# HGRN2 head: spacer instructions ahead of the predicated score copies and the Pool gate work; decode attention: position of the PE wait on the exponentials

A Trainium2 kernel in raw Bass, reviewed for correctness before it was run.

## The reference

~~~python
import math
import jax, jax.numpy as jnp
from jax import lax
import numpy as np
D_MODEL = 1024
BATCH = 1
SEQ = 512
DEPTH = 1
DEC_BATCH = 8
DEC_SEQ = 4
PAST_LEN = 2048
PAGE_SIZE = 128
D_MIX = D_MODEL
D_HGRN = D_MIX // 2
H_HGRN = 4
DK_HGRN = D_HGRN // H_HGRN
DV_HGRN = D_HGRN // H_HGRN
D_FOX = D_MIX - D_HGRN
H_FOX = 8
DH_FOX = D_FOX // H_FOX
D_FF = 2816
CHUNK_HGRN = 64
Q_BLOCK = 128
EPS = 1e-6
TINY = 1e-30
NEG = -1e30
D_IN = 4 * D_HGRN + 3 * D_FOX + H_FOX
kernel_name = 'hymba_hgrn2_fox_macaron_step'
def rmsnorm(x, g):
    xf = x.astype(jnp.float32)
    y = xf * lax.rsqrt(jnp.mean(xf * xf, axis=-1, keepdims=True) + EPS)
    return (y * g.astype(jnp.float32)).astype(x.dtype)
def headnorm(o, gain):
    h, d = o.shape[-2], o.shape[-1]
    y = o * lax.rsqrt(jnp.mean(o * o, axis=-1, keepdims=True) + EPS)
    y = y * gain.astype(jnp.float32).reshape(h, d)
    return y.reshape(o.shape[:-2] + (h * d,))
def swiglu(h, w_in, w_out):
    a, b = jnp.split(h @ w_in, 2, axis=-1)
    return (jax.nn.silu(a) * b) @ w_out
def hgrn_lower_bounds(lb_param):
    p = jax.nn.softmax(lb_param.astype(jnp.float32), axis=0)
    return jnp.cumsum(p, axis=0) - p[0]
def hgrn2(a_q, a_f, a_i, a_g, lb, gain, state0):
    bn, t_len, _ = a_q.shape
    f32 = jnp.float32
    f_gate = lb + (1.0 - lb) * jax.nn.sigmoid(a_f.astype(f32))
    logf = jnp.log(jnp.maximum(f_gate, TINY))
    k = 1.0 - f_gate
    q = a_q.astype(f32)
    v = a_i.astype(f32)
    c = math.gcd(t_len, CHUNK_HGRN)
    n = t_len // c
    def chunks(a):
        return a.reshape(bn, n, c, H_HGRN, a.shape[-1] // H_HGRN).transpose(1, 0, 3, 2, 4)
    qc, kc, lfc, vc = chunks(q), chunks(k), chunks(logf), chunks(v)
    causal = jnp.tril(jnp.ones((c, c), dtype=bool))[:, :, None]
    def step(s_prev, inp):
        qb, kb, lfb, vb = inp
        a_cum = jnp.cumsum(lfb, axis=2)
        diff = a_cum[:, :, :, None, :] - a_cum[:, :, None, :, :]
        decay = jnp.where(causal, jnp.exp(jnp.where(causal, diff, 0.0)), 0.0)
        scores = jnp.einsum('bhtd,bhsd,bhtsd->bhts', qb, kb, decay)
        o = jnp.einsum('bhts,bhsv->bhtv', scores, vb) + jnp.einsum('bhtd,bhdv->bhtv', qb * jnp.exp(a_cum), s_prev)
        a_last = a_cum[:, :, -1:, :]
        s_new = jnp.exp(a_last[:, :, 0, :])[..., None] * s_prev + jnp.einsum('bhsd,bhsv->bhdv', kb * jnp.exp(a_last - a_cum), vb)
        return s_new, o
    s_fin, oc = lax.scan(step, state0.astype(f32), (qc, kc, lfc, vc))
    o = oc.transpose(1, 0, 3, 2, 4).reshape(bn, t_len, H_HGRN, DV_HGRN)
    o = headnorm(o, gain) * jax.nn.silu(a_g.astype(f32))
    return o.astype(a_q.dtype), s_fin.astype(state0.dtype)
def fox_prompt(q, k, v, logf):
    bn, t_len = q.shape[0], q.shape[1]
    f32 = jnp.float32
    scale = DH_FOX ** -0.5
    qf, kf, vf = q.astype(f32) * scale, k.astype(f32), v.astype(f32)
    cum = jnp.cumsum(logf, axis=1).transpose(0, 2, 1)
    nb = t_len // Q_BLOCK
    qb = qf.reshape(bn, nb, Q_BLOCK, H_FOX, DH_FOX).transpose(1, 0, 2, 3, 4)
    cb = cum.reshape(bn, H_FOX, nb, Q_BLOCK).transpose(2, 0, 1, 3)
    pos_q = jnp.arange(t_len).reshape(nb, Q_BLOCK)
    pos_k = jnp.arange(t_len)
    def block(args):
        qi, ci, pq = args
        s = jnp.einsum('bqhd,bkhd->bhqk', qi, kf) + ci[..., None] - cum[:, :, None, :]
        s = jnp.where(pq[:, None] >= pos_k[None, :], s, NEG)
        p = jax.nn.softmax(s, axis=-1)
        return jnp.einsum('bhqk,bkhd->bqhd', p, vf)
    o = lax.map(block, (qb, cb, pos_q))
    return o.transpose(1, 0, 2, 3, 4).reshape(bn, t_len, H_FOX, DH_FOX)
def fox_decode(q, k, v, logf, k_past, v_past, logf_past):
    f32 = jnp.float32
    t_len = q.shape[1]
    p_len = k_past.shape[1]
    scale = DH_FOX ** -0.5
    qf = q.astype(f32) * scale
    lfp = logf_past.astype(f32)
    suffix = (lax.cumsum(lfp, axis=1, reverse=True) - lfp).transpose(0, 2, 1)
    cq = jnp.cumsum(logf, axis=1).transpose(0, 2, 1)
    s_past = jnp.einsum('bqhd,bkhd->bhqk', qf, k_past.astype(f32)) + cq[..., None] + suffix[:, :, None, :]
    s_new = jnp.einsum('bqhd,bkhd->bhqk', qf, k.astype(f32)) + cq[..., :, None] - cq[..., None, :]
    causal = jnp.tril(jnp.ones((t_len, t_len), dtype=bool))
    s_new = jnp.where(causal, s_new, NEG)
    p = jax.nn.softmax(jnp.concatenate([s_past, s_new], axis=-1), axis=-1)
    o = jnp.einsum('bhqk,bkhd->bqhd', p[..., :p_len], v_past.astype(f32))
    return o + jnp.einsum('bhqk,bkhd->bqhd', p[..., p_len:], v.astype(f32))
def token_mix(h, w_in, f_bias, lb, hgrn_gain, fox_gain, w_out, state0, attend):
    bn, t_len, _ = h.shape
    p = h @ w_in
    cuts = [D_HGRN, 2 * D_HGRN, 3 * D_HGRN, 4 * D_HGRN, 4 * D_HGRN + D_FOX, 4 * D_HGRN + 2 * D_FOX, 4 * D_HGRN + 3 * D_FOX]
    a_q, a_f, a_i, a_g, f_q, f_k, f_v, f_f = jnp.split(p, cuts, axis=-1)
    o_a, s_fin = hgrn2(a_q, a_f, a_i, a_g, lb, hgrn_gain, state0)
    q = f_q.reshape(bn, t_len, H_FOX, DH_FOX)
    k = f_k.reshape(bn, t_len, H_FOX, DH_FOX)
    v = f_v.reshape(bn, t_len, H_FOX, DH_FOX)
    logf = jax.nn.log_sigmoid(f_f.astype(jnp.float32) + f_bias.astype(jnp.float32))
    o_f = headnorm(attend(q, k, v, logf), fox_gain).astype(h.dtype)
    out = jnp.concatenate([o_a, o_f], axis=-1) @ w_out
    return out, k, v, logf, s_fin
def setup_inputs(seed: int = 0) -> dict:
    key = jax.random.key(seed)
    ks = jax.random.split(key, 24)
    n_pages = PAST_LEN // PAGE_SIZE
    n_used = DEC_BATCH * n_pages
    n_pool = n_used + max(1, n_used // 4)
    nrm = jax.random.normal
    f32 = jnp.float32
    page_table = jax.random.permutation(ks[0], n_pool)[:n_used].reshape(DEC_BATCH, n_pages).astype(jnp.int32)
    return {
        'x_prompt': nrm(ks[1], (BATCH, SEQ, D_MODEL), f32),
        'x_sample': nrm(ks[2], (DEC_BATCH, DEC_SEQ, D_MODEL), f32),
        'cache_k': nrm(ks[3], (DEPTH, n_pool, PAGE_SIZE, H_FOX, DH_FOX), f32),
        'cache_v': nrm(ks[4], (DEPTH, n_pool, PAGE_SIZE, H_FOX, DH_FOX), f32),
        'cache_logf': jax.nn.log_sigmoid(3.0 + nrm(ks[5], (DEPTH, n_pool, PAGE_SIZE, H_FOX), f32)),
        'state_hgrn': 0.5 * nrm(ks[6], (DEPTH, DEC_BATCH, H_HGRN, DK_HGRN, DV_HGRN), f32),
        'page_table': page_table,
        'norm_ffn1': 1.0 + 0.02 * nrm(ks[7], (DEPTH, D_MODEL), f32),
        'ffn1_w_in': nrm(ks[8], (DEPTH, D_MODEL, 2 * D_FF), f32) * D_MODEL ** -0.5,
        'ffn1_w_out': nrm(ks[9], (DEPTH, D_FF, D_MODEL), f32) * D_FF ** -0.5,
        'norm_mix': 1.0 + 0.02 * nrm(ks[10], (DEPTH, D_MODEL), f32),
        'w_in_mix': nrm(ks[11], (DEPTH, D_MODEL, D_IN), f32) * D_MODEL ** -0.5,
        'hgrn_lb': nrm(ks[12], (DEPTH, D_HGRN), f32),
        'fox_f_bias': 3.0 + 0.5 * nrm(ks[13], (DEPTH, H_FOX), f32),
        'hgrn_out_gain': 1.0 + 0.02 * nrm(ks[14], (DEPTH, D_HGRN), f32),
        'fox_out_gain': 1.0 + 0.02 * nrm(ks[15], (DEPTH, D_FOX), f32),
        'w_out_mix': nrm(ks[16], (DEPTH, D_MIX, D_MODEL), f32) * D_MIX ** -0.5,
        'norm_ffn2': 1.0 + 0.02 * nrm(ks[17], (DEPTH, D_MODEL), f32),
        'ffn2_w_in': nrm(ks[18], (DEPTH, D_MODEL, 2 * D_FF), f32) * D_MODEL ** -0.5,
        'ffn2_w_out': nrm(ks[19], (DEPTH, D_FF, D_MODEL), f32) * D_FF ** -0.5,
        'norm_final': 1.0 + 0.02 * nrm(ks[20], (D_MODEL,), f32),
    }
def reference(x_prompt, x_sample, cache_k, cache_v, cache_logf, state_hgrn, page_table,
              norm_ffn1, ffn1_w_in, ffn1_w_out, norm_mix, w_in_mix, hgrn_lb, fox_f_bias,
              hgrn_out_gain, fox_out_gain, w_out_mix, norm_ffn2, ffn2_w_in, ffn2_w_out, norm_final):
    lbs = hgrn_lower_bounds(hgrn_lb)
    db = x_sample.shape[0]
    def sample_attend(l):
        k_past = cache_k[l, page_table].reshape(db, -1, H_FOX, DH_FOX)
        v_past = cache_v[l, page_table].reshape(db, -1, H_FOX, DH_FOX)
        lf_past = cache_logf[l, page_table].reshape(db, -1, H_FOX)
        return lambda q, k, v, lf: fox_decode(q, k, v, lf, k_past, v_past, lf_past)
    def run(x, state0_of, attend_of):
        ks, vs, lfs, ss = [], [], [], []
        for l in range(DEPTH):
            x = x + 0.5 * swiglu(rmsnorm(x, norm_ffn1[l]), ffn1_w_in[l], ffn1_w_out[l])
            m, k, v, lf, s_fin = token_mix(rmsnorm(x, norm_mix[l]), w_in_mix[l], fox_f_bias[l], lbs[l],
                                           hgrn_out_gain[l], fox_out_gain[l], w_out_mix[l],
                                           state0_of(l), attend_of(l))
            x = x + m
            x = x + 0.5 * swiglu(rmsnorm(x, norm_ffn2[l]), ffn2_w_in[l], ffn2_w_out[l])
            ks.append(k)
            vs.append(v)
            lfs.append(lf)
            ss.append(s_fin)
        return rmsnorm(x, norm_final), jnp.stack(ks), jnp.stack(vs), jnp.stack(lfs), jnp.stack(ss)
    zero_state = jnp.zeros((x_prompt.shape[0], H_HGRN, DK_HGRN, DV_HGRN), state_hgrn.dtype)
    y_prompt, new_k_prompt, new_v_prompt, new_logf_prompt, new_hgrn_prompt = run(
        x_prompt, lambda l: zero_state, lambda l: fox_prompt)
    y_sample, new_k_sample, new_v_sample, new_logf_sample, new_hgrn_sample = run(
        x_sample, lambda l: state_hgrn[l], sample_attend)
    return (y_prompt, y_sample, new_k_prompt, new_v_prompt, new_logf_prompt, new_hgrn_prompt,
            new_k_sample, new_v_sample, new_logf_sample, new_hgrn_sample)
_drawn_inputs = setup_inputs
def setup_inputs(seed=0):
    import zlib
    import numpy as np
    out = dict(_drawn_inputs(seed))
    spreads = {}
    factors = {'norm_ffn1': 4.959,
     'hgrn_out_gain': 8.0,
     'fox_out_gain': 5.144,
     'norm_ffn2': 8.0,
     'norm_final': 2.963}
    for name, (base, spread) in spreads.items():
        noise = np.random.default_rng([zlib.crc32(name.encode()), seed]).standard_normal(out[name].shape)
        drawn = base * np.exp(spread * noise) if base else spread * noise
        out[name] = __import__('jax').numpy.asarray(drawn.astype(out[name].dtype))
    for name, factor in factors.items():
        out[name] = (out[name] * factor).astype(out[name].dtype)
    return out
~~~

## The kernel before

This version passed the check below.

Parts that the change does not touch are left out, as marked.

~~~python
from contextlib import ExitStack
import numpy as np
import concourse.bass as bass
from concourse import mybir
F32 = mybir.dt.float32
F32R = mybir.dt.float32r
I32 = mybir.dt.int32
U8 = mybir.dt.uint8
ACT = mybir.ActivationFunctionType
ALU = mybir.AluOpType
AX_X = mybir.AxisListType.X
ds = bass.ds
P = 128
EPS = 1e-6
TINY = 1e-30
NEG = -1e30
D = 1024
SEQ = 512
DB, DS_ = 8, 4
NS = DB * DS_
T = SEQ + NS
HALF = T // 2
TT = SEQ // P
D_FF = 2816
KD = D // P
KF = D_FF // P
CHUNKS = (12, 10)
H_HG, H_FX, DH = 4, 8, 64
D_HG = D_FX = 512
D_IN = 4 * D_HG + 3 * D_FX + H_FX
MIX_TILES = (4 * D_HG + 3 * D_FX) // P
PAGES, PAGE, N_POOL = 16, 128, 160
PAST = PAGES * PAGE
UC = 2 * P
SLOT = max(CHUNKS) * UC
SCALE = DH ** -0.5
assert sum(CHUNKS) == KF and all(c % 2 == 0 for c in CHUNKS) and SEQ % P == 0
def build(nc, io):
    y_prompt, y_sample, k_prompt, v_prompt, lf_prompt, s_prompt, k_sample, v_sample, lf_sample, s_sample = io["outs"]
    ctx = ExitStack()
    with ctx:
        ROW = 4 * T
# ... lines 43 to 45 left out
        RING = T0 + 4 * ROW
        C0 = RING + 6 * 4 * SLOT
        END = nc.sbuf_usable_end
# ... lines 49 to 78 left out
        SUMSQ_AT = top[0]
        sumsq = const("sumsq", [P, T])
        SQ_AT = top[0]
# ... lines 82 to 91 left out
        ps = ctx.enter_context(nc.psum_tensor("ps", [P, 8, 512], F32))
        def sem(name):
            return ctx.enter_context(nc.semaphore(name))
# ... lines 95 to 126 left out
        P_FFN = [0, 24]
        IN_A, OUT_A = CHUNKS[0] // 2, KD // 4
        IN_B, OUT_B = CHUNKS[1] // 2, KD // 4
        P_MIX_IN = IN_A + OUT_A + IN_B + OUT_B
        MIX_PAIRS = MIX_TILES // 4
        P_MIX_OUT = P_MIX_IN + MIX_PAIRS
        P_FFN[1] = P_MIX_OUT + KD // 4
        N_CONST_LOADS = 11
        N_TOK = [P] * TT + [NS]
# ... lines 136 to 141 left out
        SS = unit_psum(1, 1)
        block = ctx.enter_context(nc.Block())
        T_Q, T_F, T_I, T_G, T_FQ, T_FK, T_FV = (4 * n for n in range(7))
        LEVELS = (6, 5, 4, 3, 2, 1, 0)
        DIAG = len(LEVELS)
# ... lines 147 to 183 left out
        cum_d = nc.dram_tensor("cum_scratch", (2, H_FX, SEQ), F32, kind="Internal").ap()
# ... lines 185 to 347 left out
        def mid_vector(dve):
            dve.wait_ge(ff_ready, 1)
            dve.wait_ge(gains_landed, 16 * N_CONST_LOADS)
            nc.vector.tensor_scalar(fx_z[:, :], ffT[:, :], f_bias[:, 0:1], None, ALU.add).then_inc(fx_step, 1)
            dve.wait_ge(fx_step, 1)
            nc.vector.tensor_scalar(fx_t[:, :], fx_z[:, :], -1.0, None, ALU.mult).then_inc(fx_step, 1)
            dve.wait_ge(fx_step, 2)
            nc.vector.tensor_tensor(fx_t[:, :], fx_t[:, :], fx_z[:, :], ALU.min).then_inc(fx_step, 1)
# ... lines 356 to 370 left out
            nc.vector.tensor_tensor_scan(fx_cum[:, :], fx_reset[:, :], fx_lf[:, :], 0.0, ALU.mult,
                                         ALU.add).then_inc(fx_step, 1)
            dve.wait_ge(fx_step, 7)
            nc.vector.tensor_scalar(fx_ncum[:, :], fx_cum[:, :], -1.0, None, ALU.mult).then_inc(fx_step, 1)
            dve.wait_ge(lft_done, 1)
            nc.vector.tensor_copy(lf_nat[:, 0:TT, :], ps[:, 6, 0:TT * H_FX].rearrange("p (i h) -> p i h", h=H_FX))
# ... lines 377 to 381 left out
            def maxima(h, j):
                for t in range(TT):
                    dve.wait_ge(fs_done, h * TT + (t + 1))
                    tile = ps[:, t, t * P:(t + 1) * P]
                    nc.vector.tensor_tensor(tile, tile, neg_mask[:, :], ALU.add).then_inc(fs_masked, 1)
                    dve.wait_ge(fs_masked, h * (2 * TT) + (2 * t + 1))
                    nc.vector.tensor_reduce(fx_max[:, j, t:t + 1], ps[:, t, 0:(t + 1) * P], AX_X, ALU.max)\
# ... lines 389 to 392 left out
            def normalise(h, j):
                for t in range(TT):
# ... lines 395 to 397 left out
                    row = prob[j][:, t, 0:(t + 1) * P]
                    nc.vector.tensor_scalar(row, row, fx_inv[:, j, t:t + 1], None, ALU.mult).then_inc(fs_prob, 1)
            def copy_out(h, j, i):
                dve.wait_ge(fo_done, h + 1)
# ... lines 402 to 443 left out
        def mix_prologue(dve):
# ... lines 445 to 463 left out
            dve.wait_ge(lb_step, 5)
            nc.vector.tensor_scalar(one_lb[:, :], lb[:, :], -1.0, 1.0, ALU.mult, ALU.add).then_inc(lb_step, 1)
        def make_mix_consts(pool):
            nc.gpsimd.iota(tok_t[:, :], pattern=[[0, TT], [1, P]], base=0, channel_multiplier=0).then_inc(iota_done, 1)
# ... lines 468 to 492 left out
            nc.gpsimd.affine_select(two_heads[:, :].rearrange("p (a c) -> p a c", c=DH), ones[:, :].rearrange(
                "p (a c) -> p a c", c=DH), pattern=[[-DH, 2], [0, DH]], compare_op=ALU.is_ge, fill=0.0, base=0,
                channel_multiplier=1).then_inc(const_done, 1)
            nc.gpsimd.affine_select(d_later[:, :], ones[:, :], pattern=[[-1, P]], compare_op=ALU.is_ge, fill=0.0,
                                    base=0, channel_multiplier=1).then_inc(const_done, 1)
            nc.gpsimd.affine_select(d_sel[:, :], d_sel[:, :], pattern=[[-H_FX, DS_]], compare_op=ALU.is_ge, fill=0.0,
# ... lines 499 to 517 left out
        NL = len(LEVELS)
        S_LEVELS = [n for n, level in enumerate(LEVELS) if 2 ** (level + 1) <= DS_]
        h_act = Steps("hg_act", "exp_neg_f exp_neg_g stage_i ln_f ln_small exp_end exp_cum v_nat v_nat_s exp0 exp1 exp2 "
                      "k_nat k_nat_s exp3 exp4 exp5 exp6 out out_s ln_ms root out_hi")
        h_dve = Steps("hg_dve", "one_plus sigma f k log_f cum dend dend_s d0q d0k recip_g " +
                      " ".join((f"d{n + 1}q d{n + 1}k " if n + 1 < NL else "") + f"m{n}q m{n}k" +
                               (f" p{n - 1}" if n else "") + (" state0 state1 state2 state3" if n == 4 else "")
                               for n in range(NL)) +
                      f" p{NL - 1} p_diag ps0 ps1 ps2 snew ms r2 r3 r4 y y2 out_lo")
        h_pe = Steps("hg_pe", "it diag lv0 lv1 kt lv2 lv3 state lv4 lv5 lv6 lvs sstate out out_s ss")
        h_pool = Steps("hg_pool", "clip_f clip_small one_plus_g k_end q_cum v_wide sdec silu_g sq")
# ... lines 529 to 531 left out
        h_c1 = buf("h_c1", [P, T])
        h_c2 = buf("h_c2", [P, T])
        h_A = buf("h_cum", [P, T])
        h_ex = [buf(f"h_ex{n}", [P, T]) for n in range(2)]
        h_qk = [buf(f"h_qk{n}", [P, T]) for n in range(2)]
        h_eA = buf("h_exp_cum", [P, T])
        h_qA = buf("h_q_cum", [P, T])
        h_kE = buf("h_k_end", [P, T])
        h_i = buf("h_values", [P, T])
        h_g = buf("h_gate", [P, T])
        h_o = buf("h_out", [P, T])
        h_ms = buf("h_ms", [P, T])
        h_r = buf("h_r", [P, T])
        h_v = buf("h_v_nat", [P, TT + 1, P])
        h_kn = buf("h_k_nat", [P, TT + 1, P])
        h_sc = buf("h_scores", [P, SEQ])
        h_scs = buf("h_scores_s", [NS, NS])
        h_S = buf("h_states", [P, TT, P])
        h_S0 = buf("h_states_in", [P, DB, P])
        h_Sn = buf("h_states_out", [P, DB, P])
        h_vw = buf("h_v_wide", [NS, DB, P])
        bmask = const("bmask", [NS, DB])
        sc_zero, bmask_step = sem("sc_zero"), sem("bmask_step")
        S0_landed, S_stored, Sn_stored = sem("S0_landed"), sem("S_stored"), sem("Sn_stored")
        def mid2_sync(sp):
            sp.wait_ge(fo_copied, H_FX)
            sp.wait_ge(v_stored, 16 * (TT + 1))
            sp.wait_ge(lf_stored, 32)
            def load_states(h):
                sp.dma_start(h_S0[:, :, :], io["state_hgrn"][0].rearrange("b h k v -> k h b v")[:, ds(h, 1), :, :]
                             .rearrange("k o b v -> k (o b) v")).then_inc(S0_landed, 16)
            def store_states(h):
                sp.wait_ge(h_dve.sem, h_dve.after("state3", h))
                sp.dma_start(s_prompt[0, 0, ds(h, 1)].rearrange("o k v -> k (o v)"), h_S[:, TT - 1, :]).then_inc(S_stored, 16)
                sp.wait_ge(h_dve.sem, h_dve.after("snew", h))
                sp.dma_start(s_sample[0].rearrange("b h k v -> k h b v")[:, ds(h, 1), :, :]
                             .rearrange("k o b v -> k (o b) v"), h_Sn[:, :, :]).then_inc(Sn_stored, 16)
            load_states(0)
            store_states(0)
            with sp.Fori(1, H_HG) as i:
                sp.wait_ge(h_pe.sem, h_pe.after("out_s", i - 1))
                sp.wait_ge(h_pool.sem, h_pool.after("sdec", i - 1))
                load_states(i)
# ... lines 575 to 655 left out
        def mid2_scalar(act):
            def head(i, first=False):
                def go(out, src, func, **kw):
                    nc.scalar.activation(out, src, func, **kw).then_inc(h_act.sem, 1)
                if first:
# ... lines 661 to 693 left out
                act.wait_ge(h_dve.sem, h_dve.after("ms", i))
                go(h_r[:, :], h_ms[:, :], ACT.Ln)
                act.wait_ge(h_act.sem, h_act.after("ln_ms", i))
                go(h_r[:, :], h_r[:, :], ACT.Exp, scale=-0.5)
                act.wait_ge(h_dve.sem, h_dve.after("y2", i))
                go(o_hi[:, ds(i, 1), :].rearrange("p o t -> p (o t)"), h_o[:, :], ACT.Copy)
            head(0, first=True)
            with act.Fori(1, H_HG) as i:
                head(i)
            mid3_scalar(act)
        def mid2_vector(dve):
            def blocks(t, level, c):
                m = 2 ** level
                v = t[:, 0:c].rearrange("p (b h m) -> p b h m", h=2, m=m)
                return v[:, :, 0, :], v[:, :, 1, :], v[:, :, 0, m - 1:m].to_broadcast([P, c // (2 * m), m])
            dve.wait_ge(fo_done, H_FX)
            nc.vector.memset(h_sc[:, :], 0.0).then_inc(sc_zero, 1)
            nc.vector.memset(h_scs[:, :], 0.0).then_inc(sc_zero, 1)
            dve.wait_ge(sc_zero, 2)
            def head(i, first=False):
# ... lines 714 to 721 left out
                act_done("exp_neg_f")
                nc.vector.tensor_scalar(h_f[:, :], h_f[:, :], 1.0, None, ALU.add).then_inc(h_dve.sem, 1)
                own("one_plus")
                nc.vector.reciprocal(h_f[:, :], h_f[:, :]).then_inc(h_dve.sem, 1)
                own("sigma")
                nc.vector.tensor_scalar(h_f[:, :], h_f[:, :], one_lb[:, ds(i, 1)], lb[:, ds(i, 1)], ALU.mult,
                                        ALU.add).then_inc(h_dve.sem, 1)
                own("f")
                nc.vector.tensor_scalar(h_k[:, :], h_f[:, :], -1.0, 1.0, ALU.mult, ALU.add).then_inc(h_dve.sem, 1)
                act_done("ln_small")
                nc.vector.tensor_tensor(h_c1[:, :], h_c1[:, :], h_c2[:, :], ALU.add).then_inc(h_dve.sem, 1)
                own("log_f")
                nc.vector.tensor_tensor_scan(h_A[:, :], hg_reset[:, :], h_c1[:, :], 0.0, ALU.mult,
                                             ALU.add).then_inc(h_dve.sem, 1)
                own("cum")
                def diffs(n):
                    c = SEQ if LEVELS[n] > 1 else T
                    a_k, a_q, a_r = blocks(h_A, LEVELS[n], c)
                    d_k, d_q, _ = blocks(h_ex[n % 2], LEVELS[n], c)
                    nc.vector.tensor_tensor(d_q, a_q, a_r, ALU.subtract).then_inc(h_dve.sem, 1)
                    nc.vector.tensor_tensor(d_k, a_r, a_k, ALU.subtract).then_inc(h_dve.sem, 1)
                def decayed(n):
                    c = SEQ if LEVELS[n] > 1 else T
                    act_done(f"exp{n}")
                    if n >= 2:
                        pe_done(f"lv{n - 2}")
                    e_k, e_q, _ = blocks(h_ex[n % 2], LEVELS[n], c)
                    k, _, _ = blocks(h_k, LEVELS[n], c)
                    _, q, _ = blocks(mix_tile(T_Q, i), LEVELS[n], c)
                    o_k, o_q, _ = blocks(h_qk[n % 2], LEVELS[n], c)
                    nc.vector.tensor_tensor(o_q, q, e_q, ALU.mult).then_inc(h_dve.sem, 1)
                    nc.vector.tensor_tensor(o_k, k, e_k, ALU.mult).then_inc(h_dve.sem, 1)
                def pick(n):
                    pe_done(f"lv{n}")
                    if n:
                        own(f"p{n - 1}")
                    nc.vector.copy_predicated(h_sc[:, :], hg_mask[:, n, :], ps[:, n % 2, :]).then_inc(h_dve.sem, 1)
                end = h_A[:, P - 1:SEQ:P].rearrange("p (c o) -> p c o", o=1)
                ends = h_A[:, SEQ + DS_ - 1:T:DS_].rearrange("p (c o) -> p c o", o=1)
                nc.vector.tensor_tensor(h_c1[:, 0:SEQ].rearrange("p (c t) -> p c t", t=P), end.to_broadcast([P, TT, P]),
                                        h_A[:, 0:SEQ].rearrange("p (c t) -> p c t", t=P), ALU.subtract).then_inc(h_dve.sem, 1)
                nc.vector.tensor_tensor(h_c1[:, SEQ:T].rearrange("p (c t) -> p c t", t=DS_),
                                        ends.to_broadcast([P, DB, DS_]),
                                        h_A[:, SEQ:T].rearrange("p (c t) -> p c t", t=DS_), ALU.subtract).then_inc(h_dve.sem, 1)
                diffs(0)
                pool_done("one_plus_g")
                nc.vector.reciprocal(h_g[:, :], h_g[:, :]).then_inc(h_dve.sem, 1)
                for n in range(NL):
                    if n + 1 < NL:
                        if n:
                            own(f"m{n - 1}k")
                        diffs(n + 1)
                    decayed(n)
                    if n:
                        pick(n - 1)
                    if n == 4:
                        pe_done("state")
                        act_done("exp_cum")
                        if not first:
                            dve.wait_ge(S_stored, i * 16)
                        for c in range(TT):
                            new = ps[:, 5, c * P:(c + 1) * P]
                            if c == 0:
                                nc.vector.tensor_copy(h_S[:, 0, :], new).then_inc(h_dve.sem, 1)
                                continue
                            own(f"state{c - 1}")
                            nc.vector.scalar_tensor_tensor(h_S[:, c, :], h_S[:, c - 1, :],
                                                           h_eA[:, c * P + P - 1:c * P + P], new, ALU.mult,
                                                           ALU.add).then_inc(h_dve.sem, 1)
                pick(NL - 1)
                pe_done("diag")
                own(f"p{NL - 1}")
                nc.vector.copy_predicated(h_sc[:, :], hg_mask[:, DIAG, :], ps[:, 2, :]).then_inc(h_dve.sem, 1)
                pe_done("lvs")
                for m, n in enumerate(S_LEVELS + [DIAG]):
                    if m:
                        own(f"ps{m - 1}")
                    nc.vector.copy_predicated(h_scs[:, :], hg_mask[0:NS, n, 0:NS], ps[0:NS, 7, m * NS:(m + 1) * NS])\
                        .then_inc(h_dve.sem, 1)
                pe_done("sstate")
                pool_done("sdec")
                flat = h_Sn[:, :, :].rearrange("p b v -> p (b v)")
                nc.vector.tensor_tensor(flat, flat, ps[:, 3:5, :].rearrange("p b c -> p (b c)"), ALU.add)\
                    .then_inc(h_dve.sem, 1)
                pe_done("ss")
                nc.vector.tensor_scalar(halves(h_ms[:, :]), ps[:, 0:2, 0:HALF], 1.0 / P, EPS, ALU.mult, ALU.add)\
                    .then_inc(h_dve.sem, 1)
                act_done("root")
                nc.vector.tensor_tensor(h_c2[:, :], h_r[:, :], h_r[:, :], ALU.mult).then_inc(h_dve.sem, 1)
                own("r2")
                nc.vector.scalar_tensor_tensor(h_c2[:, :], h_c2[:, :], -0.5, h_ms[:, :], ALU.mult, ALU.mult)\
                    .then_inc(h_dve.sem, 1)
                own("r3")
                nc.vector.scalar_tensor_tensor(h_r[:, :], h_c2[:, :], 1.5, h_r[:, :], ALU.add, ALU.mult)\
                    .then_inc(h_dve.sem, 1)
                own("r4")
                pool_done("sq")
                nc.vector.scalar_tensor_tensor(h_o[:, :], h_o[:, :], hg_gain[:, ds(i, 1)], h_r[:, :], ALU.mult, ALU.mult)\
                    .then_inc(h_dve.sem, 1)
                own("y")
                nc.vector.tensor_tensor(h_o[:, :], h_o[:, :], h_g[:, :], ALU.mult).then_inc(h_dve.sem, 1)
                act_done("out_hi")
                nc.vector.tensor_tensor(o_lo[:, ds(i, 1), :].rearrange("p o t -> p (o t)"), h_o[:, :],
                                        o_hi[:, ds(i, 1), :].rearrange("p o t -> p (o t)").bitcast(F32),
                                        ALU.subtract).then_inc(h_dve.sem, 1)
            head(0, first=True)
            with dve.Fori(1, H_HG) as i:
                head(i)
            mid3_vector(dve)
        def mid2_gpsimd(pool):
            def head(i, first=False):
                def go(op):
                    op.then_inc(h_pool.sem, 1)
                def dve_done(step, turn=i):
                    pool.wait_ge(h_dve.sem, h_dve.after(step, turn))
                dve_done("f")
                go(nc.gpsimd.tensor_scalar(h_c1[:, :], h_f[:, :], 2.0 ** -60, None, ALU.max))
                go(nc.gpsimd.tensor_scalar(h_c2[:, :], h_f[:, :], 2.0 ** -60, TINY, ALU.min, ALU.max))
                pool.wait_ge(h_act.sem, h_act.after("exp_neg_g", i))
                go(nc.gpsimd.tensor_scalar(h_g[:, :], h_g[:, :], 1.0, None, ALU.add))
                pool.wait_ge(h_act.sem, h_act.after("exp_end", i))
                go(nc.gpsimd.tensor_tensor(h_kE[:, :], h_k[:, :], h_c1[:, :], ALU.mult))
                pool.wait_ge(h_act.sem, h_act.after("exp_cum", i))
                go(nc.gpsimd.tensor_tensor(h_qA[:, :], mix_tile(T_Q, i), h_eA[:, :], ALU.mult))
                pool.wait_ge(h_act.sem, h_act.after("v_nat_s", i))
                go(nc.gpsimd.tensor_tensor(h_vw[:, :, :], h_v[0:NS, TT:TT + 1, :].to_broadcast([NS, DB, P]),
                                           bmask[:, :].rearrange("t (b o) -> t b o", o=1).to_broadcast([NS, DB, P]), ALU.mult))
                pool.wait_ge(S0_landed, i * 16 + 16)
                if not first:
                    pool.wait_ge(Sn_stored, i * 16)
                dec = h_eA[:, SEQ + DS_ - 1:T:DS_].rearrange("p (b o) -> p b o", o=1).to_broadcast([P, DB, P])
                go(nc.gpsimd.tensor_tensor(h_Sn[:, :, :], h_S0[:, :, :], dec, ALU.mult))
                dve_done("recip_g")
                go(nc.gpsimd.tensor_tensor(h_g[:, :], h_g[:, :], mix_tile(T_G, i), ALU.mult))
                pool.wait_ge(h_act.sem, h_act.after("out_s", i))
                go(nc.gpsimd.tensor_tensor(h_ms[:, :], h_o[:, :], h_o[:, :], ALU.mult))
            head(0, first=True)
            with pool.Fori(1, H_HG) as i:
                head(i)
            mid3_gpsimd(pool)
        NR = DS_ * H_FX
        NB2 = 2 * NR
        GR = 4
        N_GR = PAGES // GR
        NJ = D_FX // P
        ITEMS = N_GR * NJ
        V_FIRST = 6
        V_AFTER = {n: [] for n in range(ITEMS)}
# ... lines 870 to 873 left out
        SCORES_AT = {6: 0, 10: 1, 14: 2}
# ... lines 875 to 917 left out
        suf_d = nc.dram_tensor("suffix_scratch", (DB * PAGES, H_FX, PAGE), F32, kind="Internal").ap()
# ... lines 919 to 936 left out
        N_SC = N_GR + 1
        def mid3_sync(sp):
# ... lines 939 to 941 left out
            def page_loads(b, g, cache, dst, landed):
                for m in range(GR):
                    page = sp.value_load(page_row[0:1, ds(b * PAGES + (g * GR + m), 1)], min_val=0, max_val=N_POOL - 1)
                    sp.dma_start(dst[g % 2][:, m, :], cache[0, ds(page, 1)].rearrange("o s h d -> (o s) (h d)"))\
                        .then_inc(landed[g % 2], 16)
            def keys(b, g, free=None):
                if free is not None:
                    sp.wait_ge(kT_done, free)
                page_loads(b, g, io["cache_k"], d_k, dk_landed)
            def values(b, g, free=None):
                if free is not None:
                    sp.wait_ge(vl_done, free)
                page_loads(b, g, io["cache_v"], d_v, dv_landed)
            def suffix(b, free=None):
                if free is not None:
                    sp.wait_ge(s1_done, free)
# ... lines 958 to 998 left out
        def new_rows_vector(dve):
            nc.vector.tensor_copy(d_e8[:, :].rearrange("k (t h) -> k t h", h=H_FX),
                                  ident[0:H_FX, 0:H_FX].rearrange("k (o h) -> k o h", o=1).to_broadcast([H_FX, DS_, H_FX]))\
                .then_inc(dc_step, 1)
            nc.vector.tensor_reduce(d_hm[:, :], ident[0:NR, 0:NR].rearrange("p (t h) -> p h t", h=H_FX), AX_X,
                                    ALU.add).then_inc(dc_step, 1)
            nc.vector.memset(d_nb[:, :], NEG).then_inc(dc_step, 1)
            dve.wait_ge(dvn_hi, 1)
# ... lines 1007 to 1012 left out
            def each(t):
                return t[:, :].rearrange("p (o s) -> p o s", o=1).to_broadcast([NR, DB, DS_])
            nc.vector.tensor_tensor(d_cqx[:, :, :], own, each(d_sel), ALU.mult).then_inc(dc_step, 1)
            nc.vector.tensor_tensor(d_nb[:, :].rearrange("p (b c) -> p b c", b=DB)[:, :, 0:DS_], each(d_causal), own,
                                    ALU.subtract).then_inc(dc_step, 1)
            dve.wait_ge(dc_step, 6)
            nc.vector.tensor_reduce(d_cq[:, :], d_cqx[:, :, :], AX_X, ALU.add).then_inc(dc_step, 1)
        def new_rows_scalar(act):
            act.wait_ge(v_copied, TT + 1)
            nc.scalar.activation(d_vnh[:, :], v_nat[0:NS, TT, :], ACT.Copy).then_inc(dvn_hi, 1)
        def mid3_tensor(pe):
            def items(b):
                return b * ITEMS
            def keysT(b, n):
                g, j = divmod(n, NJ)
                if j == 0:
                    pe.wait_ge(dk_landed[g % 2], b * (2 * GR * 16) + (g // 2 + 1) * GR * 16)
                if not (isinstance(b, int) and b == 0 and n < 4):
                    pe.wait_ge(kl_done, items(b) + (n - 3))
                for m in range(GR):
                    mm = pe.transpose(ps[:, j, m * PAGE:(m + 1) * PAGE], d_k[g % 2][:, m, j * P:(j + 1) * P], ident[:, :])
                mm.then_inc(kT_done, 1)
            def qk(b, n):
                g, j = divmod(n, NJ)
                if n == 0:
                    pe.wait_ge(ql_done, b * 2 + 2)
                if j == 0 and not (isinstance(b, int) and b == 0 and g < 2):
                    last = {0: 0, 1: -1, 2: 1, 3: 2}[g]
                    pe.wait_ge(s1_done, b * N_SC + last)
                    pe.wait_ge(sx_done, b * N_SC + last)
                    if g == 1:
                        pe.wait_ge(ptl_done, b * 2)
                pe.wait_ge(kl_done, items(b) + (n + 1))
                q = d_q[:, j * NB2:(j + 1) * NB2]
                pe.matmul(ps[0:NB2, 4 + g % 2, :], q, d_kh[:, j, :], start=(j == 0), stop=False, skip_group_check=True)
                pe.matmul(ps[0:NR, 4 + g % 2, :], q[:, 0:NR], d_kl[:, j, :], start=False, stop=(j == NJ - 1),
                          skip_group_check=True).then_inc(qk_done, 1)
            def new_keys(b):
                pe.wait_ge(s1_done, b * N_SC + 3)
                pe.wait_ge(sx_done, b * N_SC + 3)
                for j in range(NJ):
                    q = d_q[:, j * NB2:(j + 1) * NB2]
                    pe.matmul(ps[0:NB2, 4, 0:NS], q, d_knh[:, j, :], start=(j == 0), stop=False, skip_group_check=True)
                    mm = pe.matmul(ps[0:NR, 4, 0:NS], q[:, 0:NR], d_knl[:, j, :], start=False, stop=(j == NJ - 1),
                                   skip_group_check=True)
                mm.then_inc(new_done, 1)
            def probsT(b):
                pe.wait_ge(dexp_done, b + 1)
                for m in range(PAGES):
                    pe.transpose(ps[:, 7, m * NR:(m + 1) * NR], d_s[:, m * PAGE:(m + 1) * PAGE], ident[0:NR, 0:NR])
                pe.transpose(ps[0:NS, 5, 0:NR], d_s[:, PAST:PAST + NS], ident[0:NR, 0:NR]).then_inc(pT_done, 1)
            def pv(b, m):
                if m == 0:
                    pe.wait_ge(ptl_done, b * 2 + 2)
                    if not (isinstance(b, int) and b == 0):
                        pe.wait_ge(o_step, b * 3)
                    pe.wait_ge(vl_done, b * PAGES + 1)
                elif m < PAGES:
                    pe.wait_ge(vl_done, b * PAGES + (m + 1))
                hi, lo, p = (d_vh[:, m % 4, :], d_vl[:, m % 4, :], d_pT[:, m, :]) if m < PAGES else \
                    (d_vnh[:, :], d_vnl[:, :], d_pTn[:, :])
                pe.matmul(ps[0:NB2, 6, :], p, hi, start=(m == 0), stop=False, skip_group_check=True)
                pe.matmul(ps[0:NR, 6, :], p[:, 0:NR], lo, start=False, stop=(m == PAGES), skip_group_check=True)\
                    .then_inc(pv_done, 1)
            def turn(b, with_keys=True, with_values=True):
                for n in range(ITEMS):
                    if with_keys:
                        keysT(b, n)
                        if n >= 2:
                            qk(b, n - 2)
                    if with_values:
                        if n == 3:
                            probsT(b - 1)
                        for m in V_AFTER[n]:
                            pv(b - 1, m)
                if with_keys:
                    qk(b, ITEMS - 2)
                    qk(b, ITEMS - 1)
                    new_keys(b)
                if with_values:
                    pv(b - 1, PAGES)
            pe.wait_ge(lf_scan, H_FX)
            pe.matmul(ps[:, 7, 0:H_FX], d_later[:, :], d_tot[:, :], start=True, stop=True).then_inc(tot_done, 1)
            pe.wait_ge(dkn_lo, 1)
            turn(0, with_values=False)
            with pe.Fori(1, DB) as b:
                turn(b)
            turn(DB, with_keys=False)
            pe.wait_ge(o_step, 3 * DB)
            for b in range(DB):
                mm = pe.transpose(ps[0:DH, 4, b * NR:(b + 1) * NR], d_od[:, b, :], ident[0:NR, 0:NR])
# ... lines 1104 to 1114 left out
        def mid3_scalar(act):
            act.wait_ge(h_dve.sem, h_dve.after("out_lo", H_HG - 1))
            nc.scalar.activation(d_knh[:, :, :], pT[:, T_FK:T_FK + NJ, SEQ:T], ACT.Copy).then_inc(dkn_hi, 1)
            act.wait_ge(dq_zero, 1)
            def turn(b, with_keys=True, with_values=True):
                if with_keys:
                    if not (isinstance(b, int) and b == 0):
                        act.wait_ge(new_done, b)
                    for p in range(2):
# ... lines 1124 to 1127 left out
                for n in range(ITEMS):
                    if with_keys:
                        act.wait_ge(kT_done, b * ITEMS + (n + 1))
                        if not (isinstance(b, int) and b == 0 and n < 4):
                            act.wait_ge(qk_done, b * ITEMS + (n - 3))
                        nc.scalar.activation(d_kh[:, n % NJ, :], ps[:, n % NJ, :], ACT.Copy).then_inc(kh_done, 1)
                    if with_values:
                        if n == 1:
                            act.wait_ge(dmx_done, (b - 1) * 2 + 2)
                            nc.scalar.activation(d_s[:, :], d_s[:, :], ACT.Exp, bias=d_small[:, 1:2],
                                                 accum_out=d_small[:, 2:3]).then_inc(dexp_done, 1)
                        if n == V_FIRST - 1:
                            act.wait_ge(pT_done, b)
# ... lines 1141 to 1182 left out
        def mid3_vector(dve):
# ... lines 1184 to 1194 left out
            nc.vector.tensor_tensor(d_inc[:, :, :], d_tot[:, :].rearrange("p (h o) -> p h o", o=1)
                                    .to_broadcast([P, H_FX, PAGE]), d_inc[:, :, :], ALU.subtract).then_inc(suf_ready, 1)
            dve.wait_ge(dkn_hi, 1)
            nc.vector.tensor_tensor(d_knl[:, :, :], pT[:, T_FK:T_FK + NJ, SEQ:T], d_knh[:, :, :].bitcast(F32),
                                    ALU.subtract).then_inc(dkn_lo, 1)
            def add_scores(b, g):
# ... lines 1201 to 1208 left out
                else:
                    dve.wait_ge(new_done, b + 1)
                    src, dst, bias = ps[0:NR, 4, 0:NS], d_s[:, PAST:PAST + NS], d_nb[:, ds(b * NS, NS)]
                nc.vector.scalar_tensor_tensor(dst, src, d_cq[:, ds(b, 1)], bias, ALU.add, ALU.add).then_inc(s1_done, 1)
            def turn(b, with_keys=True, with_values=True):
                if with_values:
                    dve.wait_ge(s2_done, b * N_SC)
                    nc.vector.tensor_reduce(d_small[:, 0:1], d_s[:, :], AX_X, ALU.max).then_inc(dmx_done, 1)
                    dve.wait_ge(dmx_done, b * 2 - 1)
                    nc.vector.tensor_scalar(d_small[:, 1:2], d_small[:, 0:1], -1.0, None, ALU.mult).then_inc(dmx_done, 1)
                if with_keys:
                    dve.wait_ge(qh_done, b * 2 + 2)
# ... lines 1221 to 1227 left out
                for n in range(ITEMS):
# ... lines 1229 to 1232 left out
                    if with_values:
                        if n == 3:
                            dve.wait_ge(dexp_done, b)
                            nc.vector.reciprocal(d_small[:, 3:4], d_small[:, 2:3]).then_inc(dinv_done, 1)
                        if n == V_FIRST - 1:
# ... lines 1238 to 1247 left out
                if with_values:
                    dve.wait_ge(ox_done, b)
                    nc.vector.tensor_tensor(d_o[:, :], ps[0:NR, 6, :], d_ox[:, :], ALU.add).then_inc(o_step, 1)
                    dve.wait_ge(o_step, b * 3 - 2)
                    o3 = d_o[:, :].rearrange("r (h d) -> r h d", d=DH)
# ... lines 1253 to 1269 left out
            for i in range(NJ):
# ... lines 1271 to 1279 left out
                dve.wait_ge(fn_v, 5 * i + 3)
                nc.vector.scalar_tensor_tensor(r[:, :], t[:, :], 1.5, r[:, :], ALU.add, ALU.mult).then_inc(fn_v, 1)
                dve.wait_ge(fn_v, 5 * i + 4)
                o = oF[:, T_FV + i, :]
# ... lines 1284 to 1287 left out
        def mid3_gpsimd(pool):
# ... lines 1289 to 1291 left out
            def add_low(b, g):
# ... lines 1293 to 1297 left out
                else:
                    s, x = d_s[:, PAST:PAST + NS], d_x[:, 0:NS]
                nc.gpsimd.tensor_tensor(s, s, x, ALU.add).then_inc(s2_done, 1)
            def turn(b, with_keys=True, with_values=True):
                for n in range(ITEMS):
                    if with_keys and n in SCORES_AT:
# ... lines 1304 to 1389 left out
        def _(pe):
            pe.wait_ge(const_ready, 2)
            for i in range(TT + 1):
                n = N_TOK[i]
                pe.wait_ge(x_landed[i], 16)
                for q in range(2):
# ... lines 1396 to 1401 left out
                    mm.then_inc(xt_done, 1)
            def unit(pair, j, kt, x_hi, x_lo, x_wait=None, first=False, second_tile=None):
                pe.wait_ge(w_hi_ready, 2 * pair + j + 1)
                pe.wait_ge(w_lo_ready, 2 * pair + j + 1)
                if not first:
                    pe.wait_ge(drained, 2 * pair + j - 1)
                for t in range(2):
                    if t and second_tile:
                        second_tile()
                    for k in range(kt):
                        if x_wait is not None and t == 0:
                            x_wait(k)
                        w = [s[j][:, k * UC + t * P:k * UC + (t + 1) * P] for s in (w_hi, w_lo)]
# ... lines 1415 to 1483 left out
        def _(act):
# ... lines 1485 to 1495 left out
            def root_mean_square(stage):
                act.wait_ge(ms_ready, stage)
                nc.scalar.activation(root[:, :], ms[:, :], ACT.Sqrt).then_inc(root_ready, 1)
            def gate_step(pair, j, q, f, tile, next_kt, stage=None):
                if stage is not None:
                    root_mean_square(stage)
# ... lines 1502 to 1567 left out
        def _(dve):
# ... lines 1569 to 1579 left out
            def mean_squares(stage):
                dve.wait_ge(ss_done, stage)
                nc.vector.tensor_scalar(halves(ms[:, :]), SS, 1.0 / D, EPS, ALU.mult, ALU.add).then_inc(ms_ready, 1)
                dve.wait_ge(root_ready, stage)
                r = rstd[:, :, :].rearrange("p s c -> p (s c)")
# ... lines 1585 to 1590 left out
                dve.wait_ge(rstd_step, 4 * stage - 1)
                nc.vector.scalar_tensor_tensor(r, root[:, :], 1.5, r, ALU.add, ALU.mult).then_inc(rstd_step, 1)
                dve.wait_ge(rstd_step, 4 * stage)
            def gate_step(pair, j, q, f, tile, next_kt, stage=None):
                dve.wait_ge(mm_done, 2 * pair + j + 1)
                if stage is not None:
# ... lines 1597 to 1695 left out
        def _(pool):
            nc.gpsimd.memset(ones[:, :], 1.0).then_inc(const_ready, 1)
            pool.wait_ge(const_ready, 1)
            nc.gpsimd.affine_select(ident[:, :], ones[:, :], pattern=[[-1, P]], compare_op=ALU.is_equal, fill=0.0,
                                    base=0, channel_multiplier=1).then_inc(const_ready, 1)
            make_mix_consts(pool)
            def squares(stage, x_wait):
                for d in range(KD):
# ... lines 1704 to 1713 left out
                    add = nc.gpsimd.tensor_tensor(sumsq[:, :], sumsq[:, :], sq[:, :], ALU.add)
                    add.then_inc(sq_added, 1)
                pool.wait_ge(sq_added, (stage + 1) * KD)
                pool.sem_inc(sumsq_ready, 1)
# ... lines 1718 to 1722 left out
_INS = ["x_prompt", "x_sample", "cache_k", "cache_v", "cache_logf", "state_hgrn", "page_table", "norm_ffn1",
        "ffn1_w_in", "ffn1_w_out", "norm_mix", "w_in_mix", "hgrn_lb", "fox_f_bias", "hgrn_out_gain", "fox_out_gain",
        "w_out_mix", "norm_ffn2", "ffn2_w_in", "ffn2_w_out", "norm_final"]
_OUTS = [(1, SEQ, D), (DB, DS_, D), (1, 1, SEQ, H_FX, DH), (1, 1, SEQ, H_FX, DH), (1, 1, SEQ, H_FX),
         (1, 1, H_HG, P, P), (1, DB, DS_, H_FX, DH), (1, DB, DS_, H_FX, DH), (1, DB, DS_, H_FX), (1, DB, H_HG, P, P)]
def kernel(**inputs):
# ... lines 1729 to 1732 left out
    for name in _INS:
        a = np.ascontiguousarray(inputs[name])
        arrays[f"in_{name}"] = a
        io[name] = nc.dram_tensor(f"in_{name}", a.shape, mybir.dt.from_np(a.dtype), kind="ExternalInput").ap()
    io["outs"] = [nc.dram_tensor(f"out_{i}", s, F32, kind="ExternalOutput").ap() for i, s in enumerate(_OUTS)]
# ... lines 1738 to 1741 left out
~~~

## The change

The change puts a one-column write to a new `settled` tile ahead of each in-place `copy_predicated` into `h_sc` and `h_scs`, so that each predicated copy follows an unrelated VectorE instruction. GpSimd likewise gets a one-column multiply at the start of each head, and its gate step becomes a `tensor_tensor` add of a broadcast column of ones instead of a `tensor_scalar` add. In the decode loop TensorE takes its wait for the softmax exponentials a little earlier, before the score matmul that precedes the probability transposes. Results and semaphore counts are meant to stay as they were.

~~~diff
--- before.py
+++ after.py
@@ -549,8 +549,9 @@
         h_S = buf("h_states", [P, TT, P])
         h_S0 = buf("h_states_in", [P, DB, P])
         h_Sn = buf("h_states_out", [P, DB, P])
         h_vw = buf("h_v_wide", [NS, DB, P])
+        settled = const("settled", [P, NL + 5])
         bmask = const("bmask", [NS, DB])
         sc_zero, bmask_step = sem("sc_zero"), sem("bmask_step")
         S0_landed, S_stored, Sn_stored = sem("S0_landed"), sem("S_stored"), sem("Sn_stored")
         def mid2_sync(sp):
@@ -750,12 +751,15 @@
                     _, q, _ = blocks(mix_tile(T_Q, i), LEVELS[n], c)
                     o_k, o_q, _ = blocks(h_qk[n % 2], LEVELS[n], c)
                     nc.vector.tensor_tensor(o_q, q, e_q, ALU.mult).then_inc(h_dve.sem, 1)
                     nc.vector.tensor_tensor(o_k, k, e_k, ALU.mult).then_inc(h_dve.sem, 1)
+                def settle(n):
+                    nc.vector.memset(settled[:, n:n + 1], 0.0)
                 def pick(n):
                     pe_done(f"lv{n}")
                     if n:
                         own(f"p{n - 1}")
+                    settle(n)
                     nc.vector.copy_predicated(h_sc[:, :], hg_mask[:, n, :], ps[:, n % 2, :]).then_inc(h_dve.sem, 1)
                 end = h_A[:, P - 1:SEQ:P].rearrange("p (c o) -> p c o", o=1)
                 ends = h_A[:, SEQ + DS_ - 1:T:DS_].rearrange("p (c o) -> p c o", o=1)
                 nc.vector.tensor_tensor(h_c1[:, 0:SEQ].rearrange("p (c t) -> p c t", t=P), end.to_broadcast([P, TT, P]),
@@ -790,13 +794,15 @@
                                                            ALU.add).then_inc(h_dve.sem, 1)
                 pick(NL - 1)
                 pe_done("diag")
                 own(f"p{NL - 1}")
+                settle(NL)
                 nc.vector.copy_predicated(h_sc[:, :], hg_mask[:, DIAG, :], ps[:, 2, :]).then_inc(h_dve.sem, 1)
                 pe_done("lvs")
                 for m, n in enumerate(S_LEVELS + [DIAG]):
                     if m:
                         own(f"ps{m - 1}")
+                    settle(NL + 1 + m)
                     nc.vector.copy_predicated(h_scs[:, :], hg_mask[0:NS, n, 0:NS], ps[0:NS, 7, m * NS:(m + 1) * NS])\
                         .then_inc(h_dve.sem, 1)
                 pe_done("sstate")
                 pool_done("sdec")
@@ -834,12 +840,13 @@
                     op.then_inc(h_pool.sem, 1)
                 def dve_done(step, turn=i):
                     pool.wait_ge(h_dve.sem, h_dve.after(step, turn))
                 dve_done("f")
+                nc.gpsimd.tensor_tensor(settled[:, NL + 4:NL + 5], ones[:, 0:1], ones[:, 1:2], ALU.mult)
                 go(nc.gpsimd.tensor_scalar(h_c1[:, :], h_f[:, :], 2.0 ** -60, None, ALU.max))
                 go(nc.gpsimd.tensor_scalar(h_c2[:, :], h_f[:, :], 2.0 ** -60, TINY, ALU.min, ALU.max))
                 pool.wait_ge(h_act.sem, h_act.after("exp_neg_g", i))
-                go(nc.gpsimd.tensor_scalar(h_g[:, :], h_g[:, :], 1.0, None, ALU.add))
+                go(nc.gpsimd.tensor_tensor(h_g[:, :], h_g[:, :], ones[:, 0:1].to_broadcast([P, T]), ALU.add))
                 pool.wait_ge(h_act.sem, h_act.after("exp_end", i))
                 go(nc.gpsimd.tensor_tensor(h_kE[:, :], h_k[:, :], h_c1[:, :], ALU.mult))
                 pool.wait_ge(h_act.sem, h_act.after("exp_cum", i))
                 go(nc.gpsimd.tensor_tensor(h_qA[:, :], mix_tile(T_Q, i), h_eA[:, :], ALU.mult))
@@ -1056,9 +1063,8 @@
                     mm = pe.matmul(ps[0:NR, 4, 0:NS], q[:, 0:NR], d_knl[:, j, :], start=False, stop=(j == NJ - 1),
                                    skip_group_check=True)
                 mm.then_inc(new_done, 1)
             def probsT(b):
-                pe.wait_ge(dexp_done, b + 1)
                 for m in range(PAGES):
                     pe.transpose(ps[:, 7, m * NR:(m + 1) * NR], d_s[:, m * PAGE:(m + 1) * PAGE], ident[0:NR, 0:NR])
                 pe.transpose(ps[0:NS, 5, 0:NR], d_s[:, PAST:PAST + NS], ident[0:NR, 0:NR]).then_inc(pT_done, 1)
             def pv(b, m):
@@ -1077,10 +1083,12 @@
             def turn(b, with_keys=True, with_values=True):
                 for n in range(ITEMS):
                     if with_keys:
                         keysT(b, n)
-                        if n >= 2:
-                            qk(b, n - 2)
+                    if with_values and n == 3:
+                        pe.wait_ge(dexp_done, b)
+                    if with_keys and n >= 2:
+                        qk(b, n - 2)
                     if with_values:
                         if n == 3:
                             probsT(b - 1)
                         for m in V_AFTER[n]:
~~~

## The check

The check is the build for the chip, then a run in the instruction-level simulator with its race detector on. The run must end, and the outputs must be finite and agree with the reference within bounds. The ways it can end:

A. it passes
B. a data race: two accesses to the same memory (SBUF, PSUM or DRAM) that nothing orders, a PSUM bank conflict among them
C. a semaphore race: a wait that different increments can meet, or an increment or clear that is not ordered with a wait and can change what the wait sees
D. deadlock or hang: instructions wait on each other for ever, whether the build finds the cycle, the simulator stops, or the run times out
E. NaN or inf turns up in an output or on the way
F. wrong values: finite, but they differ from the reference by more than the check allows
G. a read of memory that was never written or still holds another tile's data, or an access out of bounds
H. the build refuses the kernel: no space, an operand or instruction that the hardware rules do not allow, or a check of the builder such as low-precision accumulation
I. the chip stops the program with an error

## The review, before the run

**PE wait on `dexp_done` (deadlock is the main risk).**
- `probsT(b - 1)` used to wait for `(b-1)+1 = b`. The new `pe.wait_ge(dexp_done, b)` waits for the same count. It runs in exactly the turns that call `probsT`, because both are under `with_values` and `n == 3`. Turn 0 skips both and `turn(DB, with_keys=False)` keeps both.
- What is new is that `qk(b, 1)` now sits behind the wait. By then PE has issued `keysT(b, 0..3)` and `qk(b, 0)`.
- ACT issues the exponential at its n = 1. Before that it needs `kT_done` ≥ 16b+2, which `keysT(b, 1)` gives. It also needs `qk_done` ≥ 16b-2, which the previous turn gives, and `dmx_done` ≥ 2b.
- DVE produces both `dmx_done` increments at the top of its turn, from `s2_done` ≥ 5b. Those are the previous turn's five score groups, the last fed by `new_keys(b - 1)`.
- `qk(b, 0)` needs `kl_done` ≥ 16b+1, from DVE's n = 0. `keysT(b, 3)` needs only 16b.
- Nothing before the exponential depends on `qk(b, 1)`, so there is no cycle. The order between the exponential's write of `d_s` and the transposes' read still holds, and only extra ordering is added.

**Semaphore counts.** The new `memset` and the new Pool multiply carry no increment. The `Steps` lists for `hg_dve` and `hg_pool` are unchanged. The replaced add is still wrapped in `go`, so `one_plus_g` keeps its place. No wait shifts by one.

**`settled` columns.**
- NL = 7, so the tile has 12 columns.
- `pick` uses columns 0–6 and the diagonal uses column 7.
- `S_LEVELS` holds levels 1 and 0, so with DIAG there are three passes, on columns 8–10.
- Pool uses column 11. Every column is in bounds, and DVE and Pool never share one. Nothing reads the tile.

**Write after write across heads (least trusted).**
- Each column is rewritten once per head, by an instruction without its own increment.
- On DVE, each `memset` is followed by a counted `copy_predicated`. DVE later waits on its own count, for example `own("p0")` for the picks and `own("r2")` after the last passes. A later increment covers the earlier `memset` if the engine completes in order.
- On Pool, `sq` of head i is awaited by DVE in `pool_done("sq")`. DVE then reaches `f` of head i+1, which Pool awaits in `dve_done("f")`. That closes the chain.
- The counted scheme already relies on in-order completion, since one semaphore numbers every step. PE also leaves all but the last transpose of a group without an increment. A detector that demanded a separate increment for every VectorE write would object here, but nothing shown suggests one.

**The Pool add.**
- `ones` has 128 columns, as the `pattern=[[-1, P]]` selects show. Pool itself wrote it and waited in `pool.wait_ge(const_ready, 1)`.
- `ones[:, 0:1].to_broadcast([P, T])` is a zero-step read, as in the neighbouring `to_broadcast` operands.
- Input and output `h_g` are the same exact range, after the same `exp_neg_g` wait. In fp32, x + 1 is unchanged.
- All operands lie in SBUF, so the Trainium skill's PSUM page, which bars GpSimd from PSUM, is respected.

**In-place predicated copies.** `own(f"p{n-1}")` still stands before the spacer, so the read of `h_sc` remains ordered. PE's fill of `ps[:, n % 2, :]` is still awaited by `pe_done`.

**Space.** `const("settled", ...)` adds a tile of 48 bytes of data per partition beside `bmask`. The 4-byte alignment of later fp32 tiles survives. The allocator's limit is not visible, so a small chance of refusal remains, as does a small chance that shifted constants meet a fixed-address buffer.

**Numerics.** No value that reaches an output changes.

Chances: A 0.87, B 0.05, C 0.01, D 0.02, E 0.005, F 0.01, G 0.01, H 0.02, I 0.005.

Forecast: A.

## The result

The version passed the check.

## An earlier try

An earlier version of this change failed with a data race:

~~~text
RaceCondition: Single-core race (core 0)
WRITE(settled_149) without proper synchronization with prior op WRITE(settled_149) which is Pool instruction #69, but this WRITE is only synchronized with Pool instructions through #68.
Prior Instruction I-9807 :  PL Memset wait:S[hg_dve]>=3 out=[dt.float32@settled_149_set+1:[[2, 128], [1, 1]]] mode=Const constant=0 
Current Instruction I-9811 :  PL Memset wait:S[hg_act]>=2 out=[dt.float32@settled_149_set+1:[[2, 128], [1, 1]]] mode=Const constant=0 
~~~

From that version to this one:

~~~diff
--- before.py
+++ after.py
@@ -544,19 +544,19 @@
         h_r = buf("h_r", [P, T])
         h_v = buf("h_v_nat", [P, TT + 1, P])
         h_kn = buf("h_k_nat", [P, TT + 1, P])
         h_sc = buf("h_scores", [P, SEQ])
         h_scs = buf("h_scores_s", [NS, NS])
         h_S = buf("h_states", [P, TT, P])
         h_S0 = buf("h_states_in", [P, DB, P])
         h_Sn = buf("h_states_out", [P, DB, P])
         h_vw = buf("h_v_wide", [NS, DB, P])
-        settled = const("settled", [P, 2])
+        settled = const("settled", [P, NL + 5])
         bmask = const("bmask", [NS, DB])
         sc_zero, bmask_step = sem("sc_zero"), sem("bmask_step")
         S0_landed, S_stored, Sn_stored = sem("S0_landed"), sem("S_stored"), sem("Sn_stored")
         def mid2_sync(sp):
             sp.wait_ge(fo_copied, H_FX)
             sp.wait_ge(v_stored, 16 * (TT + 1))
             sp.wait_ge(lf_stored, 32)
             def load_states(h):
                 sp.dma_start(h_S0[:, :, :], io["state_hgrn"][0].rearrange("b h k v -> k h b v")[:, ds(h, 1), :, :]
@@ -746,25 +746,25 @@
                     act_done(f"exp{n}")
                     if n >= 2:
                         pe_done(f"lv{n - 2}")
                     e_k, e_q, _ = blocks(h_ex[n % 2], LEVELS[n], c)
                     k, _, _ = blocks(h_k, LEVELS[n], c)
                     _, q, _ = blocks(mix_tile(T_Q, i), LEVELS[n], c)
                     o_k, o_q, _ = blocks(h_qk[n % 2], LEVELS[n], c)
                     nc.vector.tensor_tensor(o_q, q, e_q, ALU.mult).then_inc(h_dve.sem, 1)
                     nc.vector.tensor_tensor(o_k, k, e_k, ALU.mult).then_inc(h_dve.sem, 1)
-                def settle():
-                    nc.vector.memset(settled[:, 0:1], 0.0)
+                def settle(n):
+                    nc.vector.memset(settled[:, n:n + 1], 0.0)
                 def pick(n):
                     pe_done(f"lv{n}")
                     if n:
                         own(f"p{n - 1}")
-                    settle()
+                    settle(n)
                     nc.vector.copy_predicated(h_sc[:, :], hg_mask[:, n, :], ps[:, n % 2, :]).then_inc(h_dve.sem, 1)
                 end = h_A[:, P - 1:SEQ:P].rearrange("p (c o) -> p c o", o=1)
                 ends = h_A[:, SEQ + DS_ - 1:T:DS_].rearrange("p (c o) -> p c o", o=1)
                 nc.vector.tensor_tensor(h_c1[:, 0:SEQ].rearrange("p (c t) -> p c t", t=P), end.to_broadcast([P, TT, P]),
                                         h_A[:, 0:SEQ].rearrange("p (c t) -> p c t", t=P), ALU.subtract).then_inc(h_dve.sem, 1)
                 nc.vector.tensor_tensor(h_c1[:, SEQ:T].rearrange("p (c t) -> p c t", t=DS_),
                                         ends.to_broadcast([P, DB, DS_]),
                                         h_A[:, SEQ:T].rearrange("p (c t) -> p c t", t=DS_), ALU.subtract).then_inc(h_dve.sem, 1)
                 diffs(0)
@@ -789,25 +789,25 @@
                                 nc.vector.tensor_copy(h_S[:, 0, :], new).then_inc(h_dve.sem, 1)
                                 continue
                             own(f"state{c - 1}")
                             nc.vector.scalar_tensor_tensor(h_S[:, c, :], h_S[:, c - 1, :],
                                                            h_eA[:, c * P + P - 1:c * P + P], new, ALU.mult,
                                                            ALU.add).then_inc(h_dve.sem, 1)
                 pick(NL - 1)
                 pe_done("diag")
                 own(f"p{NL - 1}")
-                settle()
+                settle(NL)
                 nc.vector.copy_predicated(h_sc[:, :], hg_mask[:, DIAG, :], ps[:, 2, :]).then_inc(h_dve.sem, 1)
                 pe_done("lvs")
                 for m, n in enumerate(S_LEVELS + [DIAG]):
                     if m:
                         own(f"ps{m - 1}")
-                    settle()
+                    settle(NL + 1 + m)
                     nc.vector.copy_predicated(h_scs[:, :], hg_mask[0:NS, n, 0:NS], ps[0:NS, 7, m * NS:(m + 1) * NS])\
                         .then_inc(h_dve.sem, 1)
                 pe_done("sstate")
                 pool_done("sdec")
                 flat = h_Sn[:, :, :].rearrange("p b v -> p (b v)")
                 nc.vector.tensor_tensor(flat, flat, ps[:, 3:5, :].rearrange("p b c -> p (b c)"), ALU.add)\
                     .then_inc(h_dve.sem, 1)
                 pe_done("ss")
                 nc.vector.tensor_scalar(halves(h_ms[:, :]), ps[:, 0:2, 0:HALF], 1.0 / P, EPS, ALU.mult, ALU.add)\
@@ -835,24 +835,23 @@
                 head(i)
             mid3_vector(dve)
         def mid2_gpsimd(pool):
             def head(i, first=False):
                 def go(op):
                     op.then_inc(h_pool.sem, 1)
                 def dve_done(step, turn=i):
                     pool.wait_ge(h_dve.sem, h_dve.after(step, turn))
                 dve_done("f")
-                nc.gpsimd.memset(settled[:, 1:2], 0.0)
+                nc.gpsimd.tensor_tensor(settled[:, NL + 4:NL + 5], ones[:, 0:1], ones[:, 1:2], ALU.mult)
                 go(nc.gpsimd.tensor_scalar(h_c1[:, :], h_f[:, :], 2.0 ** -60, None, ALU.max))
                 go(nc.gpsimd.tensor_scalar(h_c2[:, :], h_f[:, :], 2.0 ** -60, TINY, ALU.min, ALU.max))
                 pool.wait_ge(h_act.sem, h_act.after("exp_neg_g", i))
-                nc.gpsimd.memset(settled[:, 1:2], 0.0)
-                go(nc.gpsimd.tensor_scalar(h_g[:, :], h_g[:, :], 1.0, None, ALU.add))
+                go(nc.gpsimd.tensor_tensor(h_g[:, :], h_g[:, :], ones[:, 0:1].to_broadcast([P, T]), ALU.add))
                 pool.wait_ge(h_act.sem, h_act.after("exp_end", i))
                 go(nc.gpsimd.tensor_tensor(h_kE[:, :], h_k[:, :], h_c1[:, :], ALU.mult))
                 pool.wait_ge(h_act.sem, h_act.after("exp_cum", i))
                 go(nc.gpsimd.tensor_tensor(h_qA[:, :], mix_tile(T_Q, i), h_eA[:, :], ALU.mult))
                 pool.wait_ge(h_act.sem, h_act.after("v_nat_s", i))
                 go(nc.gpsimd.tensor_tensor(h_vw[:, :, :], h_v[0:NS, TT:TT + 1, :].to_broadcast([NS, DB, P]),
                                            bmask[:, :].rearrange("t (b o) -> t b o", o=1).to_broadcast([NS, DB, P]), ALU.mult))
                 pool.wait_ge(S0_landed, i * 16 + 16)
                 if not first:
~~~

## Which parts matter

Each of these was run through the same check:

- the change without its part at lines 1060 to 1082 (from `pe.wait_ge(dexp_done, b + 1)`) of the kernel before: passed the check

## Why

The riskiest place is the write-after-write on `settled`, and the earlier try shows a form of it that the detector refuses. That try had a two-column tile, and Pool wrote column 1 twice in one head: once after `dve_done("f")` and again after the wait for `exp_neg_g`.

The message names those two memsets. `hg_dve>=3` is the third step of "one_plus sigma f", and `hg_act>=2` is the second of "exp_neg_f exp_neg_g", so both are in `head(0)`. The second write "is only synchronized with Pool instructions through #68", one short of the first write, #69. The two counted clips between them did not help, because Pool did not wait on their increments before the second write. Program order on Pool was not accepted as ordering two writes to the same bytes.

The passing version writes Pool's column, `settled[:, NL + 4:NL + 5]`, once per head. Between one write and the next there is a full round trip:
- Pool's counted `sq` comes later in head i.
- DVE waits in `pool_done("sq")` before it writes `y`.
- DVE reaches `f` of head i + 1.
- Pool waits in `dve_done("f")` before it writes the column again.

The write itself carries no increment. The later counted `sq` covers it, and the pass is consistent with the detector reading it that way.

On DVE each `settle(n)` now has its own column, 0 to 10, so no column repeats within a head. Between heads DVE waits on its own later steps. `own("r2")` comes after all the picks and all three sample passes, and before the next head. DVE and Pool share no column, and nothing reads the tile.

A small slip could bring the race back: a second Pool memset of column 11 before the gate step would repeat the kind of pair that was reported (not run on this version). One shared DVE column is also doubtful. The picks are chained by `own(f"p{n - 1}")`, but between `settle(NL)` and the first sample pass only `pe_done("lvs")` stands, with no wait by DVE on `p_diag`; what PE waits for before `lvs` is not printed. That case was not run separately, since the failing run stopped at the Pool pair.

The Pool add computes h_g + 1 as before. `ones` is written by Pool and awaited in `pool.wait_ge(const_ready, 1)`. The add stays inside `go`, so `one_plus_g` keeps its place in the count.

The wait on `dexp_done` keeps its value: `probsT(b - 1)` used to wait for (b - 1) + 1 = b. In PE's code the wait now stands before `qk(b, n - 2)` at n = 3, which is `qk(b, 1)`. ACT issues the exponential at its n = 1. That needs `kT_done` of 16b + 2, which `keysT(b, 1)` has already supplied, and `qk_done` of 16b - 2, which the previous turn supplied. It also needs `dmx_done` of 2b, which comes from the previous turn's scores. None of this depends on `qk(b, 1)`, so the printed code shows no cycle, and the run ended. The run with the old position also passed, so either place is accepted.

The evidence does not settle whether Pool needed a `tensor_tensor` rather than a memset once the column was written once per head (not run). Nor does it show that the spacers are needed: the version before passed without them.

## On a chip

A simulator pass does not show whether the spacers change anything on a chip; nothing shown tests that. The Trainium skill's VectorE page reports stale same-engine reads when no semaphore stands between two consecutive VectorE instructions, and that in the cases measured one intervening VectorE instruction removes them. Here the in-place predicated copies already have `own(...)` waits in the code, except for the first copy into each tile in a head, where earlier waits on DVE's own steps come in between.

## The review in hindsight

The forecast was right. The deciding step was to name "Write after write across heads" as least trusted and then close it: one Pool write of the column per head, with `pool_done("sq")` and then `dve_done("f")` between two writes. The earlier try failed on the same tile with the same kind of pair, but inside one head, where no such round trip exists.

The review also checked that every column has a single writer and site, which was not so in the version that failed. It stated the condition its argument needs, that a later counted instruction covers an earlier uncounted one, and put the largest share of its doubt, 0.05 of 0.13, on B. The pass is consistent with that condition.

The reasoning on `dexp_done` was carried through with counts for ACT, DVE and PE, and the run with the old position agrees that the move makes no difference to the result.

## What to carry to other kernels

When an instruction without an increment is added, find every pair of writes to its output bytes, on the same engine too. Look for a wait that covers the first write before the second is issued. Here the detector refused two Pool memsets of one column that only program order put in order, although counted instructions and a wait on another engine's earlier step stood between them. The version that passed this check has a separate column for each place and, between two heads, a wait on a later counted step of the same engine: for Pool by way of DVE, for DVE on its own count. That relies on the later increment covering the earlier uncounted write, so check that too.
